# A change to a kernel

A Trainium2 kernel in Tile. Each change is traced through the code before it is run; then its result is given, and at the end why.

## The inputs

From the reference program:

~~~python
D_MODEL = 1024
BATCH = 1
SEQ = 4096
DEPTH = 1
D_HYENA = 768
D_LRU = 768
D_MIX = D_HYENA + D_LRU
N_HYENA_GROUPS = 12
N_LRU_HEADS = 12
LRU_HEAD_DIM = D_LRU // N_LRU_HEADS
D_IN = 4 * D_HYENA + 2 * D_LRU
HYENA_SHORT_CONV = 3
LRU_CONV = 4
FILTER_EMB_DIM = 33
FILTER_BANDS = (FILTER_EMB_DIM - 1) // 2
FILTER_HIDDEN = 64
FILTER_TARGET = 1e-2
FAST_DECAY_PCT = 0.3
SLOW_DECAY_PCT = 1.5
MIN_DECAY = math.log(FILTER_TARGET) / FAST_DECAY_PCT
MAX_DECAY = math.log(FILTER_TARGET) / SLOW_DECAY_PCT
LRU_C = 8.0
EPS = 1e-6
kernel_name = "hymba_hyena_rglru_bidir_block"
_drawn_inputs = setup_inputs
def setup_inputs(seed: int = 0) -> dict:
    key = jax.random.key(seed)
    ks = iter(jax.random.split(key, 40))
    f32 = jnp.float32
    def nrm(shape, scale):
        return jax.random.normal(next(ks), shape, f32) * scale
    x = jax.random.normal(next(ks), (BATCH, SEQ, D_MODEL), f32)
    a_c = jax.random.uniform(next(ks), (DEPTH, 2, D_LRU), f32, 0.9, 0.999)
    a_base = a_c ** (1.0 / LRU_C)
    lru_lam = jnp.log(a_base) - jnp.log1p(-a_base)
    return {
        "x": x,
        "norm_g": 1.0 + nrm((DEPTH, D_MODEL), 0.02),
        "w_in": nrm((DEPTH, D_MODEL, D_IN), D_MODEL ** -0.5),
        "hy_conv_w": nrm((DEPTH, HYENA_SHORT_CONV, 3 * D_HYENA), HYENA_SHORT_CONV ** -0.5),
        "hy_conv_b": nrm((DEPTH, 3 * D_HYENA), 0.02),
        "flt_w1": nrm((DEPTH, FILTER_EMB_DIM, FILTER_HIDDEN), FILTER_EMB_DIM ** -0.5),
        "flt_b1": nrm((DEPTH, FILTER_HIDDEN), 0.02),
        "flt_f1": 1.0 + nrm((DEPTH, FILTER_HIDDEN), 0.02),
        "flt_w2": nrm((DEPTH, FILTER_HIDDEN, FILTER_HIDDEN), FILTER_HIDDEN ** -0.5),
        "flt_b2": nrm((DEPTH, FILTER_HIDDEN), 0.02),
        "flt_f2": 1.0 + nrm((DEPTH, FILTER_HIDDEN), 0.02),
        "flt_w3": nrm((DEPTH, FILTER_HIDDEN, FILTER_HIDDEN), FILTER_HIDDEN ** -0.5),
        "flt_b3": nrm((DEPTH, FILTER_HIDDEN), 0.02),
        "flt_f3": 1.0 + nrm((DEPTH, FILTER_HIDDEN), 0.02),
        "flt_w4": nrm((DEPTH, FILTER_HIDDEN, 2 * D_HYENA), FILTER_HIDDEN ** -0.5),
        "hy_skip": nrm((DEPTH, D_HYENA), 0.5),
        "lru_conv_w": nrm((DEPTH, LRU_CONV, D_LRU), LRU_CONV ** -0.5),
        "lru_conv_b": nrm((DEPTH, D_LRU), 0.02),
        "lru_wa": nrm((DEPTH, 2, N_LRU_HEADS, LRU_HEAD_DIM, LRU_HEAD_DIM), LRU_HEAD_DIM ** -0.5),
        "lru_ba": nrm((DEPTH, 2, D_LRU), 0.02),
        "lru_wx": nrm((DEPTH, 2, N_LRU_HEADS, LRU_HEAD_DIM, LRU_HEAD_DIM), LRU_HEAD_DIM ** -0.5),
        "lru_bx": nrm((DEPTH, 2, D_LRU), 0.02),
        "lru_lam": lru_lam,
        "hy_out_g": 1.0 + nrm((DEPTH, D_HYENA), 0.02),
        "lru_out_g": 1.0 + nrm((DEPTH, D_LRU), 0.02),
        "w_out": nrm((DEPTH, D_MIX, D_MODEL), D_MIX ** -0.5),
        "final_g": 1.0 + nrm((D_MODEL,), 0.02),
    }
def setup_inputs(seed=0):
    import zlib
    import numpy as np
    out = dict(_drawn_inputs(seed))
    spreads = {}
    factors = {'norm_g': 3.19,
     'hy_conv_b': 4.44,
     'flt_b1': 8.0,
     'flt_f1': 8.0,
     'flt_b2': 8.0,
     'flt_f2': 8.0,
     'flt_b3': 8.0,
     'flt_f3': 64.0,
     'lru_ba': 25.488,
     'lru_bx': 23.331,
     'hy_out_g': 35.928,
     'lru_out_g': 33.237,
     'final_g': 7.85}
    for name, (base, spread) in spreads.items():
        noise = np.random.default_rng([zlib.crc32(name.encode()), seed]).standard_normal(out[name].shape)
        drawn = base * np.exp(spread * noise) if base else spread * noise
        out[name] = __import__('jax').numpy.asarray(drawn.astype(out[name].dtype))
    for name, factor in factors.items():
        out[name] = (out[name] * factor).astype(out[name].dtype)
    return out
~~~

## The kernel

This version passes the check below. Parts that the changes do not touch are left out, as marked.

~~~python
import itertools
import math
from contextlib import ExitStack
import numpy as np
import concourse.bass as bass
import concourse.tile as tile
from concourse import mybir
from concourse.masks import make_identity
from concourse._compat import with_exitstack
F32 = mybir.dt.float32
F32R = mybir.dt.float32r
AF = mybir.ActivationFunctionType
ALU = mybir.AluOpType
PSUM = bass.MemoryType.PSUM
DRAM = bass.MemoryType.DRAM
P = 128
L = 4096
D = 1024
C = 768
CB = C // P
KT = D // P
TC = 512
KH = 2
NR = 3
NE = 3
NO = 8
LEAD = 3
NCH = L // TC
NX = 9
S1 = 1.0
S2 = 1.0
X1 = 10
X2 = 16
S3 = 1.6
WU = 0.5
WM = 0.27
WI = 2.2
AHEAD = 3
EPS = 1e-6
TWO_PI = 2.0 * math.pi
# ... lines 41 to 43 left out
MAGIC = 1.5 * 2.0 ** 23
PI_LO = 3.1415925
def shape_constants():
# ... lines 47 to 49 left out
    bands = np.linspace(1e-4, 15, 16, dtype=f)
    ang = (w[:, None] * bands[None, :]).astype(f).astype(np.float64)
    z = np.concatenate([t[:, None], np.cos(ang), -np.sin(ang)], 1).astype(f)
    zf = np.zeros((P, L), f)
    zf[:33] = z.T
    zf[64:97, 1:] = z[:0:-1].T
    tn = np.zeros((P, 64), f)
    tn[:64] = -t.reshape(64, 64)
    trev = np.ones(L, f)
    trev[1:] = t[:0:-1]
    tn[64:] = -trev.reshape(64, 64)
    lo, hi = math.log(1e-2) / 0.3, math.log(1e-2) / 1.5
    absd = np.abs(np.linspace(lo, hi, C, dtype=f))[None, :]
    pp = np.arange(128)[:, None].astype(np.float64)
    k1 = np.arange(64)[None, :].astype(np.float64)
    fa = np.zeros((128, 128))
# ... lines 66 to 69 left out
    tb = np.zeros((128, 65, 128))
    ib = np.zeros((128, 65, 128))
    for k in range(65):
        th = TWO_PI * ((j[:, None] * (k + 128 * j[None, :])) % 8192) / 8192
        c, s = np.cos(th), np.sin(th)
        if k == 0 or k == 64:
            r = 0 if k == 0 else 64
            tb[r:r + 64, k, :64] = c
            tb[r:r + 64, k, 64:] = -s
        else:
            tb[:64, k, :64] = c
            tb[:64, k, 64:] = -s
            tb[64:, k, :64] = s
            tb[64:, k, 64:] = c
        wre = np.concatenate([c.T, s.T], 1)
        wim = np.concatenate([-s.T, c.T], 1)
# ... lines 86 to 88 left out
        if k == 64:
            wre = np.concatenate([np.zeros((64, 64)), c.T], 1)
            wim = np.concatenate([np.zeros((64, 64)), -s.T], 1)
        ib[:64, k], ib[64:, k] = wre, wim
    p64 = np.arange(64)[None, :].astype(np.float64)
    kk = np.arange(64)[:, None].astype(np.float64)
    fi = np.zeros((128, 64))
    fi[:64] = 2 * np.cos(TWO_PI * kk * p64 / 128) / 8192
    fi[0] = 1.0 / 8192
    fi[64:] = -2 * np.sin(TWO_PI * kk * p64 / 128) / 8192
    fi[64] = np.cos(math.pi * p64[0]) / 8192
    return dict(c_zf=zf, c_tn=tn, c_absd=absd.astype(f), c_fa=fa.astype(f), c_tb=tb.astype(f),
                c_ib=ib.astype(f), c_fi=fi.astype(f))
@with_exitstack
def tile_hymba_block(ctx: ExitStack, tc: tile.TileContext, a: dict, out: bass.AP, dbg=None):
    nc = tc.nc
    dram = ctx.enter_context(tc.tile_pool(name="dram", bufs=1, space=DRAM))
    cst = ctx.enter_context(tc.tile_pool(name="cst", bufs=1))
    xs = [[dram.tile([P, KH, TC], F32, name=f"xs{n}_{h}") for h in range(KT // KH)] for n in range(NCH)]
    xb_d = [dram.tile([P, L], F32, name=f"xbd{b}") for b in range(CB)]
    ut_d = dram.tile([L, C], F32, name="utd")
    x0_d = [dram.tile([P, L], F32, name=f"x0d{b}") for b in range(CB)]
    yt_d = dram.tile([L, C], F32, name="ytd")
    yl_d = [dram.tile([P, L], F32, name=f"yld{b}") for b in range(CB)]
    yf_d = [dram.tile([P, L], F32, name=f"yfd{b}") for b in range(CB)]
    s_d = [dram.tile([2, CB, P, TC], F32, name=f"sd{n}") for n in range(NCH)]
    ef_d = dram.tile([2, 64, 64, C], F32, name="efd")
    eu_d = dram.tile([2, 64, 64, C], F32, name="eud")
    ey_d = dram.tile([2, 64, 64, C], F32, name="eyd")
    ident = cst.tile([P, P], F32, name="ident")
    make_identity(nc, ident)
    identr = cst.tile([P, P], F32R, name="identr")
    nc.vector.tensor_copy(identr, ident)
    def flip(dst, src):
        nc.tensor.transpose(dst.bitcast(F32R), src, identr)
    ones = cst.tile([P, 1], F32, name="ones")
    nc.vector.memset(ones, 1.0)
    epsb = cst.tile([P, 1], F32, name="epsb")
    nc.vector.memset(epsb, EPS)
    rn = cst.tile([P, CB], F32, name="rn")
    main = ctx.enter_context(tc.tile_pool(name="main", bufs=1))
    psm = ctx.enter_context(tc.tile_pool(name="psm", bufs=1, space=PSUM))
    psctx = ExitStack()
    pcfg = dict(pool=psctx.enter_context(tc.tile_pool(name="psa", bufs=1, space=PSUM)), aux=2, hi=0)
    right = ExitStack()
    xpool = right.enter_context(tc.tile_pool(name="xpool", bufs=1, side="right"))
    NW = 8
    def mm_ps():
        return psm.tile([P, TC], F32, name="mm", bufs=2)
    def aux_ps():
        return pcfg["pool"].tile([P, 2, 512], F32, name="aux", bufs=pcfg["aux"])
# ... lines 140 to 149 left out
    def load_params(gi, eng):
        rows = xpool.tile([P, KT, P], F32, name="s4", bufs=2)[:, 0, :]
        nc.vector.memset(rows, 0.0)
        cols = cst.tile([P, P], F32, name=f"cols{gi}")
        r0 = 0
        for name, src, n in groups[gi]:
# ... lines 156 to 160 left out
        ps = aux_ps()[:, 0, 0:P]
        nc.tensor.transpose(ps, rows, ident)
        nc.vector.tensor_copy(cols, ps)
    def prm(name, i):
        t, c0 = par[name]
        return t[:, c0 + i:c0 + i + 1]
    half_b = cst.tile([P, 24], F32, name="half_b")
    sp4 = cst.tile([P, 12], F32, name="sp4")
    nsp4 = cst.tile([P, 12], F32, name="nsp4")
    fb = cst.tile([P, 3], F32, name="fb")
    def derived_params():
# ... lines 172 to 174 left out
        t = lambda n: cst.tile([P, 12], F32, name="sp_" + n)
# ... lines 176 to 195 left out
    x0w = cst.tile([P, 24], F32, name="x0w")
    def scale_x0_conv():
        hcw, c0 = par["hcw"]
        for k in range(3):
            nc.vector.tensor_tensor(x0w[:, 6 * k:6 * k + 6], hcw[:, c0 + 18 * k + 6:c0 + 18 * k + 12], rn, ALU.mult)
        hcb, c0 = par["hcb"]
        nc.vector.tensor_tensor(x0w[:, 18:24], hcb[:, c0 + 6:c0 + 12], rn, ALU.mult)
    halo = cst.tile([P, 24, 3], F32, name="halo")
    nc.gpsimd.memset(halo, 0.0)
    def split_x(raw):
        x = xpool.tile([P, 2, TC], F32R, name="x", bufs=NX)
        if pcfg["hi"] == 0:
            nc.gpsimd.tensor_copy(x[:, 0], raw)
        else:
            nc.scalar.activation(x[:, 0], raw, AF.Copy)
        nc.vector.tensor_tensor(x[:, 1], raw, x[:, 0].bitcast(F32), ALU.subtract)
        return x
    def phase_x():
        tiles = []
        with tc.tile_pool(name="xp", bufs=1, side="right") as xp:
            for n in range(NCH):
                xt = [xp.tile([P, D], F32, name="xt", bufs=4) for _ in range(4)]
                ss = xp.tile([P, 2, 4], F32, name="ss", bufs=2)
                for q in range(4):
                    t0 = n * TC + q * P
                    nc.sync.dma_start(xt[q], a["x"][0, t0:t0 + P, :])
                    for h in range(2):
                        sq = pcfg["pool"].tile([P, TC], F32, name="xt", bufs=1)
                        nc.scalar.activation(sq, xt[q][:, h * TC:(h + 1) * TC], AF.Square, accum_out=ss[:, h, q:q + 1])
                rt = xp.tile([P, 4], F32, name="rt", bufs=2)
# ... lines 226 to 228 left out
                for q in range(4):
                    nc.vector.tensor_scalar(xt[q], xt[q], rt[:, q:q + 1], None, op0=ALU.mult)
                chunk = []
                for kt in range(KT):
                    ps = pcfg["pool"].tile([P, TC], F32, name="xt", bufs=1)
                    for q in range(4):
                        nc.tensor.transpose(ps[:, q * P:(q + 1) * P], xt[q][:, kt * P:(kt + 1) * P], ident)
                    g = prm("ng", kt)
                    if kt % KH == 0:
                        raw = xpool.tile([P, KH, TC], F32, name="xraw", bufs=NR)
                    nc.scalar.activation(raw[:, kt % KH], ps, AF.Copy, scale=g)
                    chunk.append(split_x(raw[:, kt % KH]))
                    if kt % KH == KH - 1:
                        nc.sync.dma_start(xs[n][kt // KH], raw)
                yield chunk
    def load_x(n):
        chunk = []
        for h in range(KT // KH):
            raw = xpool.tile([P, KH, TC], F32, name="xraw", bufs=NR)
            nc.sync.dma_start(raw, xs[n][h])
            chunk += [split_x(raw[:, i]) for i in range(KH)]
        return chunk
    def load_w(e, i):
        stg = xpool.tile([P, KT, P], F32, name="s4", bufs=2)
        nc.sync.dma_start(stg, a["w_in"][0][:, e * P:(e + 1) * P].rearrange("(k p) e -> p k e", p=P))
        if i >= NW and "wx" not in pcfg:
            pcfg["wx"] = right.enter_context(tc.tile_pool(name="wx", bufs=1, side="right"))
        w = main.tile([P, 2, KT, P], F32R, name="w", bufs=NW) if i < NW else \
            pcfg["wx"].tile([P, 2, KT, P], F32R, name="w", bufs=2)
        nc.vector.tensor_copy(w[:, 0], stg)
        nc.vector.tensor_tensor(w[:, 1], stg, w[:, 0].bitcast(F32), ALU.subtract)
        return w
    def inproj(passes, chunks):
        nxt = next(chunks)
        wt = [load_w(e, i) for i, e in enumerate(passes[0])]
        for pi, es in enumerate(passes):
            after = passes[pi + 1] if pi + 1 < len(passes) else []
            wn = []
            for n in range(NCH):
                x = nxt
                for i, (e, w) in enumerate(zip(es, wt)):
                    if i == AHEAD and n + 1 < NCH:
                        nxt = next(chunks) if pi == 0 else load_x(n + 1)
                    if i == AHEAD and n + 1 == NCH and after:
                        nxt = load_x(0)
                    ps = mm_ps()
                    for kt in range(KT):
                        nc.tensor.matmul(ps, lhsT=w[:, 0, kt, :], rhs=x[kt][:, 0], start=kt == 0, stop=False)
                        nc.tensor.matmul(ps, lhsT=w[:, 0, kt, :], rhs=x[kt][:, 1], start=False, stop=False)
                        nc.tensor.matmul(ps, lhsT=w[:, 1, kt, :], rhs=x[kt][:, 0], start=False, stop=kt == KT - 1)
                    consume(n, e, ps)
                    if n + 1 == NCH:
                        if i == 0:
                            next(chunks, None)
                        wn += [load_w(f, i + k) for k, f in enumerate(after[i:] if i + 1 == len(es) else after[i:i + 1])]
                    yield
            wt = wn
    def conv(n, hi, ps, w, b):
        K = len(w)
        last = n == NCH - 1
        R = xpool.tile([P, TC + 8], F32, name="raw", bufs=2)
        nc.gpsimd.tensor_copy(R[:, 0:K - 1], halo[:, hi, 0:K - 1])
        nc.scalar.activation(R[:, K - 1:K - 1 + TC], ps, AF.Copy)
        if last:
            nc.gpsimd.memset(R[:, K - 1 + TC:TC + 2 * K - 3], 0.0)
        else:
            nc.gpsimd.tensor_copy(halo[:, hi, 0:K - 1], R[:, TC:TC + K - 1])
        skip = K - 2 if n == 0 else 0
        N = TC + (K - 2 if last else 0)
        y = xpool.tile([P, TC + 8], F32, name="cv", bufs=3)
        if pcfg["hi"] == 0:
            nc.gpsimd.tensor_scalar(y[:, :N], R[:, 0:N], w[0], b, op0=ALU.mult, op1=ALU.add)
        else:
            nc.scalar.activation(y[:, :N], R[:, 0:N], AF.Identity, scale=w[0], bias=b)
        for k in range(1, K):
            nc.vector.scalar_tensor_tensor(y[:, :N], R[:, k:k + N], w[k], y[:, :N], op0=ALU.mult, op1=ALU.add)
        return y, skip, N, n * TC - (K - 2)
    def store_conv(res, dst):
        y, skip, N, t0 = res
        nc.sync.dma_start(dst[:, t0 + skip:t0 + N], y[:, skip:N])
    hold = {}
    def store_u(b, res):
        y, skip, N, t0 = res
        dst = ut_d[:, b * P:(b + 1) * P]
        ps = pcfg["pool"].tile([P, 4, P], F32, name="tp", bufs=1)
        for q in range(4):
            nc.tensor.transpose(ps[:, q, :], y[:, q * P:(q + 1) * P], ident)
        th = xpool.tile([P, 4, P], F32, name="ut", bufs=2)
        nc.scalar.activation(th, ps, AF.Copy)
        if skip:
            nc.sync.dma_start(dst[0:P - 1], th[1:, 0, :])
            nc.sync.dma_start(dst[P - 1:4 * P - 1].rearrange("(q t) c -> t q c", t=P), th[:, 1:, :])
        else:
            nc.sync.dma_start(dst[t0:t0 + TC].rearrange("(q t) c -> t q c", t=P), th)
        if N > TC:
            ps = pcfg["pool"].tile([P, 4, P], F32, name="tp", bufs=1)
            nc.tensor.transpose(ps[0:1, 0, :], y[:, TC:TC + 1], ident)
            th = xpool.tile([P, 4, P], F32, name="ut", bufs=2)
            nc.scalar.activation(th[0:1, 0], ps[0:1, 0], AF.Copy)
            nc.sync.dma_start(dst[L - 1:L], th[0:1, 0])
    def consume(n, e, ps):
        if 24 <= e < 30:
            i = e - 24
            store_conv(conv(n, 18 + i, ps, [prm("lcw", 6 * k + i) for k in range(4)], prm("lcb", i)), xb_d[i])
        elif e < 18:
            if 6 <= e < 12:
                r = conv(n, e, ps, [x0w[:, 6 * k + e - 6:6 * k + e - 5] for k in range(3)], x0w[:, 12 + e:13 + e])
            else:
                r = conv(n, e, ps, [prm("hcw", 18 * k + e) for k in range(3)], prm("hcb", e))
            if e < 6:
                hold[e] = r
            elif e < 12:
                store_conv(r, x0_d[e - 6])
            else:
                y, N = r[0], r[2]
                nc.vector.tensor_tensor(y[:, :N], y[:, :N], hold.pop(e - 12)[0][:, :N], ALU.mult)
                store_u(e - 12, r)
        else:
            g = xpool.tile([P, TC + 8], F32, name="cv", bufs=3)
            nc.scalar.activation(g[:, :TC], ps, AF.Silu)
            r, i = (0, e - 18) if e < 24 else (1, e - 30)
            nc.sync.dma_start(s_d[n][r, i], g[:, :TC])
    def phase_lru():
        T = 1024
        NT = L // T
        with tc.tile_pool(name="lru", bufs=1) as lp:
            for b in range(CB):
                wg = lp.tile([P, 4, P], F32, name="wg")
# ... lines 357 to 362 left out
                for d in range(2):
# ... lines 364 to 367 left out
                    for pair in (order[0:2], order[2:4]):
                        part = []
                        for n in pair:
                            sl = slice(n * T, (n + 1) * T)
                            xb = lp.tile([P, T], F32, name="xb", bufs=2)
                            nc.sync.dma_start(xb, xb_d[b][:, sl])
                            aa = lp.tile([P, T], F32, name="aa", bufs=3)
                            bb = lp.tile([P, T], F32, name="bb", bufs=3)
                            th = lp.tile([P, T], F32, name="th", bufs=2)
                            m2 = lp.tile([P, T], F32, name="m2", bufs=2)
                            for gi, t in enumerate((th, bb)):
                                ps = aux_ps()
                                for h in range(2):
                                    nc.tensor.matmul(ps[:, h], lhsT=wg[:, 2 * d + gi, :], rhs=xb[:, h * 512:(h + 1) * 512],
                                                     start=True, stop=True)
                                nc.scalar.activation(t, ps.rearrange("p h t -> p (h t)"), AF.Tanh, scale=0.5,
                                                     bias=half_b[:, 12 * gi + c:12 * gi + c + 1])
                            nc.scalar.activation(aa, th, AF.Exp, scale=col(nsp4), bias=col(nsp4))
                            nc.scalar.activation(th, th, AF.Tanh, scale=col(sp4), bias=col(sp4))
                            nc.vector.tensor_tensor(m2, aa, aa, ALU.mult)
                            nc.vector.scalar_tensor_tensor(m2, m2, 1.0, th, op0=ALU.add, op1=ALU.mult)
                            nc.vector.scalar_tensor_tensor(bb, bb, 1.0, xb, op0=ALU.add, op1=ALU.mult)
                            part.append((n, sl, aa, bb, m2))
                            yield
                        for _, _, _, _, m2 in part:
                            nc.scalar.activation(m2, m2, AF.Sqrt, scale=0.25)
                        for n, sl, aa, bb, m2 in part:
# ... lines 395 to 398 left out
                            if d == 0:
                                ini = 0.0 if prev is None else prev[:, T - 1:T]
                                nc.vector.tensor_tensor_scan(bb, aa, bb, ini, op0=ALU.mult, op1=ALU.add)
                                nc.sync.dma_start(yf_d[b][:, sl], bb)
                            else:
                                hf = lp.tile([P, T], F32, name="hf", bufs=1)
                                nc.sync.dma_start(hf, yf_d[b][:, sl])
                                ini = 0.0 if prev is None else prev[:, 0:1]
                                nc.vector.tensor_tensor_scan(bb[:, ::-1], aa[:, ::-1], bb[:, ::-1], ini,
                                                             op0=ALU.mult, op1=ALU.add)
                                nc.gpsimd.tensor_tensor(hf, hf, bb, ALU.add)
                                nc.sync.dma_start(yl_d[b][:, sl], hf)
                            prev = bb
                        yield
    def split(dst, src):
        nc.scalar.activation(dst[:, 0], src, AF.Copy)
        nc.vector.tensor_tensor(dst[:, 1], src, dst[:, 0].bitcast(F32), ALU.subtract)
    def mm3(ps, lhs, rhs):
        for h in range(2):
            for i, (x, y) in enumerate(((0, 0), (0, 1), (1, 0))):
                nc.tensor.matmul(ps[:, h, :NH], lhsT=lhs[:, x], rhs=rhs[:, y, h * NH:(h + 1) * NH], start=i == 0, stop=i == 2)
    NH = 384
    def hv(t):
        return t[:, :, 0:NH]
    def cv2(t):
        return t.rearrange("p (h c) -> p h c", h=2)
    def phase_filter():
        with ExitStack() as st:
            hid = []
            for i in range(2):
                t = st.enter_context(tc.tile_pool(name=f"hid{i}", bufs=1)).tile([P, 2048], F32, name=f"hid{i}")
                nc.sync.dma_start(t, a["c_zf"][:, i * 2048:(i + 1) * 2048])
                hid.append(t)
            yield
            with tc.tile_pool(name="flm", bufs=1) as fm:
                T = 1024
                for li, (nm, kk_) in enumerate((("w1", 33), ("w2", 64), ("w3", 64))):
                    wb = fm.tile([P, P], F32, name="b" + nm)
                    nc.vector.memset(wb, 0.0)
                    nc.sync.dma_start(wb[0:kk_, 0:64], a["flt_" + nm][0])
                    nc.sync.dma_start(wb[64:64 + kk_, 64:], a["flt_" + nm][0])
                    for n in range(L // T):
                        hc = hid[n // 2][:, n % 2 * T:(n % 2 + 1) * T]
                        ps = aux_ps()
                        for q in range(2):
                            nc.tensor.matmul(ps[:, q], lhsT=wb, rhs=hc[:, q * 512:(q + 1) * 512], start=True, stop=True)
                        ar = fm.tile([P, T], F32, name="ar", bufs=2)
                        nc.scalar.activation(ar, ps.rearrange("p h t -> p (h t)"), AF.Identity, scale=prm(f"f{li + 1}", 0),
                                             bias=fb[:, li:li + 1])
                        kk = fm.tile([P, T], F32, name="kk", bufs=2)
# ... lines 449 to 456 left out
            fw = st.enter_context(tc.tile_pool(name="flt", bufs=1))
            w4 = fw.tile([P, 2, C], F32R, name="w4")
            w4f = fw.tile([P, C], F32, name="win", bufs=2)
# ... lines 460 to 462 left out
            absd = fw.tile([P, C], F32, name="absd")
            nc.sync.dma_start(absd, a["c_absd"].partition_broadcast(P)[:, 0, :])
            tn = fw.tile([P, 64], F32, name="tn")
            nc.sync.dma_start(tn, a["c_tn"])
            faf = fw.tile([P, C], F32, name="win", bufs=2)[:, 0:P]
            nc.sync.dma_start(faf, a["c_fa"])
            fa = fw.tile([P, 2, P], F32R, name="fa")
            split(fa, faf)
            lhs = []
            for i in range(2):
                t = fw.tile([P, 2, 64], F32, name=f"lh{i}")
                nc.gpsimd.memset(t, 0.0)
                lhs.append(t)
            acc = fw.tile([P, C], F32, name="acc")
# ... lines 477 to 479 left out
            for j in list(range(1, 64)) + [0]:
# ... lines 481 to 485 left out
                lr = fw.tile([P, 2, P], F32R, name="lr", bufs=2)
# ... lines 487 to 489 left out
                win = fw.tile([P, C], F32, name="win", bufs=2)
# ... lines 491 to 493 left out
                kw = fw.tile([P, C], F32, name="kw", bufs=3)
# ... lines 495 to 497 left out
                if j == 0:
# ... lines 499 to 503 left out
                    skr = fw.tile([P, C], F32, name="win", bufs=2)[0:1]
# ... lines 505 to 510 left out
                kr = fw.tile([P, 2, C], F32R, name="kr", bufs=1)
# ... lines 512 to 517 left out
    def phase_u():
        JB = 2
        with tc.tile_pool(name="uu", bufs=1) as up:
            f0 = up.tile([P, P], F32, name="f0")
            nc.sync.dma_start(f0[0:64], a["c_fa"][0:64])
            nc.sync.dma_start(f0[64:], a["c_fa"][0:64])
            fu = up.tile([P, 2, P], F32R, name="fu")
            nc.vector.tensor_copy(fu[:, 0], f0)
            nc.vector.tensor_tensor(fu[:, 1], f0, fu[:, 0].bitcast(F32), ALU.subtract)
            ev = eu_d.rearrange("r k j c -> (r k) j c")
            uv = ut_d.rearrange("(p j) c -> p j c", j=64)
            for g in range(64 // JB):
                ui = up.tile([64, JB, C], F32, name="uin", bufs=3)
                nc.sync.dma_start(ui, uv[:, g * JB:(g + 1) * JB, :])
                t = up.tile([P, JB, C], F32R, name="ut", bufs=2)
                nc.vector.tensor_copy(t[0:64], ui)
                nc.vector.tensor_tensor(t[64:], ui, t[0:64].bitcast(F32), ALU.subtract)
                stg = up.tile([P, JB, C], F32, name="ustg", bufs=3)
                for j in range(JB):
                    ps = aux_ps()
                    for h in range(2):
                        for w in range(2):
                            nc.tensor.matmul(ps[:, h, :NH], lhsT=fu[:, w], rhs=t[:, j, h * NH:(h + 1) * NH],
                                             start=w == 0, stop=w == 1)
                    nc.scalar.activation(cv2(stg[:, j]), hv(ps), AF.Copy)
                nc.sync.dma_start(ev[:, g * JB:(g + 1) * JB, :], stg)
                yield WU
    sgn = cst.tile([P, 1], F32, name="sgn")
    nc.vector.memset(sgn[0:64], -1.0)
    nc.vector.memset(sgn[64:], 1.0)
    def phase_mid():
        with tc.tile_pool(name="mid", bufs=1) as mp:
            def load(src, s, name):
                t = mp.tile([P, C], F32, name=name, bufs=3)
                nc.sync.dma_start(t, src[:, s].rearrange("r j c -> r j c"))
                return t
            def tabs(k):
                r = []
                for nm in ("c_tb", "c_ib"):
                    t = mp.tile([P, P], F32, name=nm, bufs=3)
                    nc.sync.dma_start(t, a[nm][:, k, :])
                    r.append(t)
                return r
            def dft(w, t):
                ps = aux_ps()
                for h in range(2):
                    nc.tensor.matmul(ps[:, h, :NH], lhsT=w, rhs=t[:, h * NH:(h + 1) * NH], start=True, stop=True)
                return hv(ps)
            def spectrum(ef, eu, tb):
                ph = dft(tb, ef)
                ha = mp.tile([P, C], F32, name="ha", bufs=2)
                hb = mp.tile([P, C], F32, name="hb", bufs=2)
                nc.scalar.activation(cv2(ha)[0:64], ph[0:64], AF.Copy)
                nc.vector.tensor_copy(cv2(ha)[64:], ph[0:64])
                nc.scalar.activation(cv2(hb)[64:], ph[64:], AF.Copy)
                nc.scalar.activation(cv2(hb)[0:64], ph[64:], AF.Copy)
                pu = dft(tb, eu)
                us = mp.tile([P, C], F32, name="us", bufs=2)
                nc.scalar.activation(cv2(us)[0:64], pu[64:], AF.Copy)
                nc.vector.tensor_copy(cv2(us)[64:], pu[0:64])
                r = mp.tile([P, C], F32, name="r", bufs=2)
                nc.vector.tensor_tensor(cv2(r), pu, cv2(ha), ALU.mult)
                nc.gpsimd.tensor_tensor(us, us, hb, ALU.mult)
                nc.vector.scalar_tensor_tensor(r, us, sgn, r, op0=ALU.mult, op1=ALU.add)
                return r
            def inverse(terms, s):
                ps = aux_ps()
                for h in range(2):
                    for m, (w, t) in enumerate(terms):
                        nc.tensor.matmul(ps[:, h, :NH], lhsT=w, rhs=t[:, h * NH:(h + 1) * NH], start=m == 0,
                                         stop=m == len(terms) - 1)
                o = mp.tile([P, C], F32, name="o", bufs=2)
                nc.scalar.activation(cv2(o), hv(ps), AF.Copy)
                nc.sync.dma_start(ey_d[:, s].rearrange("r j c -> r j c"), o)
            pend = None
            for k in range(64):
                ef, eu = load(ef_d, k, "ef"), load(eu_d, k, "eu")
                terms = []
                for kk in ((0, 64) if k == 0 else (k,)):
                    tb, ib = tabs(kk)
                    terms.append((ib, spectrum(ef, eu, tb)))
                    yield WM
                if pend is not None:
                    inverse(*pend)
                yield WM
                pend = (terms, k)
            inverse(*pend)
    def phase_iy():
        with tc.tile_pool(name="iy", bufs=1) as ip:
            fz = ip.tile([P, 2, P], F32, name="fz")
            nc.vector.memset(fz, 0.0)
            for i in range(2):
                nc.sync.dma_start(fz[:, i, 64 * i:64 * i + 64], a["c_fi"])
            fi = ip.tile([P, 2, 2, P], F32R, name="fi")
            nc.vector.tensor_copy(fi[:, 0], fz)
            nc.vector.tensor_tensor(fi[:, 1], fz, fi[:, 0].bitcast(F32), ALU.subtract)
            ev = ey_d.rearrange("r k j c -> (r k) j c")
            yv = yt_d.rearrange("(p j) c -> j p c", j=64)
            for g in range(32):
                e = ip.tile([P, 2, C], F32, name="e", bufs=NE)
                nc.sync.dma_start(e, ev[:, 2 * g:2 * g + 2, :])
                es = ip.tile([P, 2, 2, C], F32R, name="es", bufs=2)
                nc.scalar.activation(es[:, 0], e, AF.Copy)
                nc.vector.tensor_tensor(es[:, 1], e, es[:, 0].bitcast(F32), ALU.subtract)
                ps = aux_ps()
                for h in range(2):
                    m = 0
                    for i in range(2):
                        for fp, ep in ((0, 0), (0, 1), (1, 0)):
                            nc.tensor.matmul(ps[:, h, :NH], lhsT=fi[:, fp, i], rhs=es[:, ep, i, h * NH:(h + 1) * NH],
                                             start=m == 0, stop=m == 5)
                            m += 1
                o = ip.tile([P, C], F32, name="yo", bufs=3)
                nc.scalar.activation(cv2(o), hv(ps), AF.Copy)
                for i in range(2):
                    nc.sync.dma_start(yv[2 * g + i], o[64 * i:64 * i + 64])
                yield WI
    def phase_out():
        T = 256
        NM = L // T
        with tc.tile_pool(name="oa", bufs=1) as oa, tc.tile_pool(name="ob", bufs=1, side="right") as ob:
            os_ = {}
            wos = {}
            gfin = []
            def load_wo(i):
                stg = oa.tile([P, D], F32, name="ostg", bufs=1)
                nc.sync.dma_start(stg, a["w_out"][0, i * P:(i + 1) * P, :])
                g = prm("hog", i) if i < CB else prm("log", i - CB)
                w = (main.tile([P, 2, KT, P], F32R, name="w", bufs=NW) if len(wos) < NW
                     else ob.tile([P, 2, KT, P], F32R, name=f"w{i}")).rearrange("p h k e -> p h (k e)")
                nc.scalar.activation(w[:, 0], stg, AF.Copy, scale=g)
                nc.vector.scalar_tensor_tensor(w[:, 1], stg, g, w[:, 0].bitcast(F32), op0=ALU.mult, op1=ALU.subtract)
                wos[i] = w
            def prepare(m, r):
                sl = slice(m * T, (m + 1) * T)
                if m not in os_:
                    os_[m] = []
                    for q in range(2):
                        o = ob.tile([P, D], F32, name="o", bufs=NO)
                        nc.sync.dma_start(o, a["x"][0, m * T + q * P:m * T + (q + 1) * P, :])
                        os_[m].append(o)
                S = oa.tile([P, CB, T], F32, name="S", bufs=2)
                t0 = m * T % TC
                nc.sync.dma_start(S, s_d[m * T // TC][r].rearrange("i p t -> p i t")[:, :, t0:t0 + T])
                y = oa.tile([P, CB, T], F32, name="y", bufs=2)
                for b in range(CB):
                    nc.sync.dma_start(y[:, b, :], (x0_d, yl_d)[r][b][:, sl])
                if r == 0:
                    for q in range(2):
                        yt = ob.tile([P, C], F32R, name="yt", bufs=3)
                        nc.sync.dma_start(yt.bitcast(F32), yt_d[m * T + q * P:m * T + (q + 1) * P, :])
                        for h in range(2):
                            ps = mm_ps()[:, :NH].rearrange("p (b t) -> p b t", t=P)
                            for b in range(3):
                                flip(ps[:, b], yt[:, (3 * h + b) * P:(3 * h + b + 1) * P])
                            v = y[:, 3 * h:3 * h + 3, q * P:(q + 1) * P]
                            nc.vector.tensor_tensor(v, ps, v, ALU.mult)
                nc.vector.tensor_tensor(S, S, y, ALU.mult)
                nc.scalar.activation(y, y, AF.Square)
                A = oa.tile([P, 2, CB, T], F32R, name="A", bufs=2)
                nc.scalar.activation(A[:, 0], S, AF.Copy)
                nc.vector.tensor_tensor(A[:, 1], S, A[:, 0].bitcast(F32), ALU.subtract)
                sy = ob.tile([P, T], F32, name="sy", bufs=2)
                nc.vector.tensor_reduce(sy, y.rearrange("p b t -> p t b"), axis=mybir.AxisListType.X, op=ALU.add)
                pss = mm_ps()[:, 0:2]
                for q in range(2):
                    nc.tensor.matmul(pss[:, q:q + 1], lhsT=sy[:, q * P:(q + 1) * P], rhs=ones, start=True, stop=True)
                rr = ob.tile([P, 2], F32, name="rr", bufs=4)
                nc.scalar.activation(rr, pss, AF.Sqrt, scale=1.0 / C, bias=epsb)
                nc.vector.reciprocal(rr, rr)
                return A, rr
            def project(m, r, A, rr):
                for q in range(2):
                    ps = aux_ps()
                    for h in range(2):
                        sl = slice(h * 512, (h + 1) * 512)
                        for b in range(CB):
                            w = wos[r * CB + b]
                            ht, lt = A[:, 0, b, q * P:(q + 1) * P], A[:, 1, b, q * P:(q + 1) * P]
                            nc.tensor.matmul(ps[:, h], lhsT=ht, rhs=w[:, 0, sl], start=b == 0, stop=False)
                            nc.tensor.matmul(ps[:, h], lhsT=ht, rhs=w[:, 1, sl], start=False, stop=False)
                            nc.tensor.matmul(ps[:, h], lhsT=lt, rhs=w[:, 0, sl], start=False, stop=b == CB - 1)
# ... lines 700 to 702 left out
            def finish(m):
                for q, o in enumerate(os_.pop(m)):
                    sq = ob.tile([P, D], F32, name="osq", bufs=2)
                    fs = ob.tile([P, 1], F32, name="fs", bufs=4)
                    nc.scalar.activation(sq, o, AF.Square, accum_out=fs)
                    nc.scalar.activation(fs, fs, AF.Sqrt, scale=1.0 / D, bias=epsb)
                    nc.vector.reciprocal(fs, fs)
                    nc.vector.scalar_tensor_tensor(sq, o, fs, gfin[0], op0=ALU.mult, op1=ALU.mult)
                    nc.sync.dma_start(out[0, m * T + q * P:m * T + (q + 1) * P, :], sq)
# ... lines 712 to 717 left out
            for i, t in enumerate(tasks):
                nxt = prepare(*tasks[i + 1]) if i + 1 < len(tasks) else None
                if i == 0:
                    for j in range(CB):
                        load_wo(j)
                    gfin.append(ob.tile([P, D], F32, name="gfin"))
# ... lines 724 to 729 left out
    def weave(*streams):
        st = [[g, n, 0.0] for g, n in streams]
        while st:
            x = min(st, key=lambda v: v[2] / v[1])
            try:
                w = next(x[0])
                x[2] += 1.0 if w is None else w
            except StopIteration:
                st.remove(x)
    proj = inproj([[24, 25, 26, 27, 28, 29] + uvp(0), uvp(1) + uvp(2) + uvp(3) + uvp(4) + uvp(5),
                   list(range(6, 12)) + [18, 19, 20], [21, 22, 23] + list(range(30, 36))], phase_x())
    flt = phase_filter()
    load_params(0, nc.gpsimd)
    for _ in range(4):
        next(proj)
# ... lines 745 to 747 left out
    weave((itertools.islice(proj, 20), 20), (itertools.islice(flt, 12), 12))
    weave((itertools.islice(proj, 40 + X1), 40 + X1), (flt, 32 * 1.6 * S1))
    scale_x0_conv()
    weave((itertools.islice(proj, 80 + X2 - X1), 80 + X2 - X1), (phase_lru(), 72 * S2))
    psctx.close()
    pcfg.update(pool=psctx.enter_context(tc.tile_pool(name="psb", bufs=1, space=PSUM)), aux=3, hi=1)
    weave((proj, 144 - X2), (itertools.chain(phase_u(), phase_mid(), phase_iy()), (32 * WU + 129 * WM + 32 * WI) * S3))
    right.close()
    phase_out()
    psctx.close()
    if dbg:
        for name, dst in dbg.items():
            src = dict(x0=x0_d, xb=xb_d, yl=yl_d)[name]
            for b in range(CB):
                nc.sync.dma_start(dst[b * P:(b + 1) * P], src[b])
_INS = ['x', 'norm_g', 'w_in', 'hy_conv_w', 'hy_conv_b', 'flt_w1', 'flt_b1', 'flt_f1', 'flt_w2', 'flt_b2', 'flt_f2',
        'flt_w3', 'flt_b3', 'flt_f3', 'flt_w4', 'hy_skip', 'lru_conv_w', 'lru_conv_b', 'lru_wa', 'lru_ba', 'lru_wx',
        'lru_bx', 'lru_lam', 'hy_out_g', 'lru_out_g', 'w_out', 'final_g']
def kernel(**inputs):
# ... lines 767 to 772 left out
    for name, v in given.items():
        arrays[f"in_{name}_dram"] = v
        args[name] = nc.dram_tensor(f"in_{name}_dram", v.shape, mybir.dt.from_np(v.dtype), kind="ExternalInput").ap()
    out = nc.dram_tensor("out_0_dram", (1, L, D), F32, kind="ExternalOutput").ap()
    with tile.TileContext(nc, schedule_with_timeline_sim=True) as tc:
        tile_hymba_block(tc, args, out)
    r = _run(nc, [arrays], core_ids=[0])
    return r.results[0]["out_0_dram"]
~~~

## The check

Each version is built for the chip and then run in the instruction-level simulator with its race detector on. The run must end, and the outputs must be finite and agree with the reference within bounds. A version can fail by a data race, a semaphore race, a deadlock, NaN or inf, wrong values, a read of memory that it has not written, or a refusal by the build. The simulator fills memory that was never written with NaN and refuses most reads of bytes that still belong to an earlier tile. Tile gives a tile its slot at its first write; tiles of one tag take their slots in the order in which the code first writes them, while other ready work may be reordered; a deadlock over slots is found when the kernel is built.

## Change 1, to the kernel above

~~~diff
--- before.py
+++ after.py
@@ -29,7 +29,7 @@
 NX = 9
 S1 = 1.0
 S2 = 1.0
-X1 = 10
+X1 = 14
 X2 = 16
 S3 = 1.6
 WU = 0.5
@@ -97,8 +97,7 @@
     fi[0] = 1.0 / 8192
     fi[64:] = -2 * np.sin(TWO_PI * kk * p64 / 128) / 8192
     fi[64] = np.cos(math.pi * p64[0]) / 8192
-    return dict(c_zf=zf, c_tn=tn, c_absd=absd.astype(f), c_fa=fa.astype(f), c_tb=tb.astype(f),
-                c_ib=ib.astype(f), c_fi=fi.astype(f))
+    return dict(c_zf=zf, c_tn=tn, c_absd=absd.astype(f), c_fa=fa.astype(f), c_tabs=np.stack([tb, ib], 2).astype(f), c_fi=fi.astype(f))
 @with_exitstack
 def tile_hymba_block(ctx: ExitStack, tc: tile.TileContext, a: dict, out: bass.AP, dbg=None):
     nc = tc.nc
@@ -117,10 +116,6 @@
     ey_d = dram.tile([2, 64, 64, C], F32, name="eyd")
     ident = cst.tile([P, P], F32, name="ident")
     make_identity(nc, ident)
-    identr = cst.tile([P, P], F32R, name="identr")
-    nc.vector.tensor_copy(identr, ident)
-    def flip(dst, src):
-        nc.tensor.transpose(dst.bitcast(F32R), src, identr)
     ones = cst.tile([P, 1], F32, name="ones")
     nc.vector.memset(ones, 1.0)
     epsb = cst.tile([P, 1], F32, name="epsb")
@@ -248,13 +243,15 @@
             nc.sync.dma_start(raw, xs[n][h])
             chunk += [split_x(raw[:, i]) for i in range(KH)]
         return chunk
+    wx = {}
     def load_w(e, i):
         stg = xpool.tile([P, KT, P], F32, name="s4", bufs=2)
         nc.sync.dma_start(stg, a["w_in"][0][:, e * P:(e + 1) * P].rearrange("(k p) e -> p k e", p=P))
-        if i >= NW and "wx" not in pcfg:
-            pcfg["wx"] = right.enter_context(tc.tile_pool(name="wx", bufs=1, side="right"))
+        if i >= NW and i not in wx:
+            wx[i] = ExitStack()
+            pcfg[i] = wx[i].enter_context(tc.tile_pool(name=f"wx{i}", bufs=1, side="right"))
         w = main.tile([P, 2, KT, P], F32R, name="w", bufs=NW) if i < NW else \
-            pcfg["wx"].tile([P, 2, KT, P], F32R, name="w", bufs=2)
+            pcfg[i].tile([P, 2, KT, P], F32R, name="w", bufs=1)
         nc.vector.tensor_copy(w[:, 0], stg)
         nc.vector.tensor_tensor(w[:, 1], stg, w[:, 0].bitcast(F32), ALU.subtract)
         return w
@@ -282,6 +279,8 @@
                             next(chunks, None)
                         wn += [load_w(f, i + k) for k, f in enumerate(after[i:] if i + 1 == len(es) else after[i:i + 1])]
                     yield
+            for i in [i for i in wx if i >= NW + 1]:
+                wx.pop(i).close()
             wt = wn
     def conv(n, hi, ps, w, b):
         K = len(w)
@@ -313,7 +312,7 @@
         ps = pcfg["pool"].tile([P, 4, P], F32, name="tp", bufs=1)
         for q in range(4):
             nc.tensor.transpose(ps[:, q, :], y[:, q * P:(q + 1) * P], ident)
-        th = xpool.tile([P, 4, P], F32, name="ut", bufs=2)
+        th = xpool.tile([P, KT, P], F32, name="s4", bufs=2)[:, 0:4]
         nc.scalar.activation(th, ps, AF.Copy)
         if skip:
             nc.sync.dma_start(dst[0:P - 1], th[1:, 0, :])
@@ -323,7 +322,7 @@
         if N > TC:
             ps = pcfg["pool"].tile([P, 4, P], F32, name="tp", bufs=1)
             nc.tensor.transpose(ps[0:1, 0, :], y[:, TC:TC + 1], ident)
-            th = xpool.tile([P, 4, P], F32, name="ut", bufs=2)
+            th = xpool.tile([P, KT, P], F32, name="s4", bufs=2)[:, 0:4]
             nc.scalar.activation(th[0:1, 0], ps[0:1, 0], AF.Copy)
             nc.sync.dma_start(dst[L - 1:L], th[0:1, 0])
     def consume(n, e, ps):
@@ -401,7 +400,7 @@
                                 nc.vector.tensor_tensor_scan(bb, aa, bb, ini, op0=ALU.mult, op1=ALU.add)
                                 nc.sync.dma_start(yf_d[b][:, sl], bb)
                             else:
-                                hf = lp.tile([P, T], F32, name="hf", bufs=1)
+                                hf = lp.tile([P, T], F32, name="hf", bufs=2)
                                 nc.sync.dma_start(hf, yf_d[b][:, sl])
                                 ini = 0.0 if prev is None else prev[:, 0:1]
                                 nc.vector.tensor_tensor_scan(bb[:, ::-1], aa[:, ::-1], bb[:, ::-1], ini,
@@ -413,10 +412,11 @@
     def split(dst, src):
         nc.scalar.activation(dst[:, 0], src, AF.Copy)
         nc.vector.tensor_tensor(dst[:, 1], src, dst[:, 0].bitcast(F32), ALU.subtract)
-    def mm3(ps, lhs, rhs):
+    def mm3(ps, lhs, rhs, first=True, last=True):
         for h in range(2):
             for i, (x, y) in enumerate(((0, 0), (0, 1), (1, 0))):
-                nc.tensor.matmul(ps[:, h, :NH], lhsT=lhs[:, x], rhs=rhs[:, y, h * NH:(h + 1) * NH], start=i == 0, stop=i == 2)
+                nc.tensor.matmul(ps[:, h, :NH], lhsT=lhs[:, x], rhs=rhs[:, y, h * NH:(h + 1) * NH],
+                                 start=first and i == 0, stop=last and i == 2)
     NH = 384
     def hv(t):
         return t[:, :, 0:NH]
@@ -547,21 +547,23 @@
     nc.vector.memset(sgn[64:], 1.0)
     def phase_mid():
         with tc.tile_pool(name="mid", bufs=1) as mp:
-            def load(src, s, name):
-                t = mp.tile([P, C], F32, name=name, bufs=3)
-                nc.sync.dma_start(t, src[:, s].rearrange("r j c -> r j c"))
+            def load(src, s, name, eng):
+                t = mp.tile([P, 2, C], F32R, name=name, bufs=2)
+                raw = t[:, 1].bitcast(F32)
+                nc.sync.dma_start(raw, src[:, s].rearrange("r j c -> r j c"))
+                nc.scalar.activation(t[:, 0], raw, AF.Copy)
+                eng.tensor_tensor(t[:, 1], raw, t[:, 0].bitcast(F32), ALU.subtract)
                 return t
             def tabs(k):
-                r = []
-                for nm in ("c_tb", "c_ib"):
-                    t = mp.tile([P, P], F32, name=nm, bufs=3)
-                    nc.sync.dma_start(t, a[nm][:, k, :])
-                    r.append(t)
-                return r
+                t = mp.tile([P, 2, 2, P], F32R, name="tabs", bufs=2)
+                raw = mp.tile([P, 2, P], F32, name="traw", bufs=2)
+                nc.sync.dma_start(raw, a["c_tabs"][:, k])
+                nc.gpsimd.tensor_copy(t[:, 0], raw)
+                nc.gpsimd.tensor_tensor(t[:, 1], raw, t[:, 0].bitcast(F32), ALU.subtract)
+                return t[:, :, 0], t[:, :, 1]
             def dft(w, t):
                 ps = aux_ps()
-                for h in range(2):
-                    nc.tensor.matmul(ps[:, h, :NH], lhsT=w, rhs=t[:, h * NH:(h + 1) * NH], start=True, stop=True)
+                mm3(ps, w, t)
                 return hv(ps)
             def spectrum(ef, eu, tb):
                 ph = dft(tb, ef)
@@ -572,26 +574,26 @@
                 nc.scalar.activation(cv2(hb)[64:], ph[64:], AF.Copy)
                 nc.scalar.activation(cv2(hb)[0:64], ph[64:], AF.Copy)
                 pu = dft(tb, eu)
-                us = mp.tile([P, C], F32, name="us", bufs=2)
+                us = mp.tile([P, C], F32, name="us", bufs=1)
                 nc.scalar.activation(cv2(us)[0:64], pu[64:], AF.Copy)
                 nc.vector.tensor_copy(cv2(us)[64:], pu[0:64])
-                r = mp.tile([P, C], F32, name="r", bufs=2)
+                r = mp.tile([P, C], F32, name="r", bufs=3)
                 nc.vector.tensor_tensor(cv2(r), pu, cv2(ha), ALU.mult)
                 nc.gpsimd.tensor_tensor(us, us, hb, ALU.mult)
                 nc.vector.scalar_tensor_tensor(r, us, sgn, r, op0=ALU.mult, op1=ALU.add)
-                return r
+                rs = mp.tile([P, 2, C], F32R, name="rs", bufs=2)
+                split(rs, r)
+                return rs
             def inverse(terms, s):
                 ps = aux_ps()
-                for h in range(2):
-                    for m, (w, t) in enumerate(terms):
-                        nc.tensor.matmul(ps[:, h, :NH], lhsT=w, rhs=t[:, h * NH:(h + 1) * NH], start=m == 0,
-                                         stop=m == len(terms) - 1)
-                o = mp.tile([P, C], F32, name="o", bufs=2)
+                for m, (w, t) in enumerate(terms):
+                    mm3(ps, w, t, m == 0, m == len(terms) - 1)
+                o = mp.tile([P, C], F32, name="r", bufs=3)
                 nc.scalar.activation(cv2(o), hv(ps), AF.Copy)
                 nc.sync.dma_start(ey_d[:, s].rearrange("r j c -> r j c"), o)
             pend = None
             for k in range(64):
-                ef, eu = load(ef_d, k, "ef"), load(eu_d, k, "eu")
+                ef, eu = load(ef_d, k, "ef", nc.vector), load(eu_d, k, "eu", nc.gpsimd)
                 terms = []
                 for kk in ((0, 64) if k == 0 else (k,)):
                     tb, ib = tabs(kk)
@@ -601,6 +603,9 @@
                     inverse(*pend)
                 yield WM
                 pend = (terms, k)
+                if k == 0:
+                    inverse(*pend)
+                    pend = None
             inverse(*pend)
     def phase_iy():
         with tc.tile_pool(name="iy", bufs=1) as ip:
@@ -636,6 +641,8 @@
         T = 256
         NM = L // T
         with tc.tile_pool(name="oa", bufs=1) as oa, tc.tile_pool(name="ob", bufs=1, side="right") as ob:
+            identr = ob.tile([P, P], F32R, name="identr")
+            nc.vector.tensor_copy(identr, ident)
             os_ = {}
             wos = {}
             gfin = []
@@ -669,7 +676,7 @@
                         for h in range(2):
                             ps = mm_ps()[:, :NH].rearrange("p (b t) -> p b t", t=P)
                             for b in range(3):
-                                flip(ps[:, b], yt[:, (3 * h + b) * P:(3 * h + b + 1) * P])
+                                nc.tensor.transpose(ps[:, b].bitcast(F32R), yt[:, (3 * h + b) * P:(3 * h + b + 1) * P], identr)
                             v = y[:, 3 * h:3 * h + 3, q * P:(q + 1) * P]
                             nc.vector.tensor_tensor(v, ps, v, ALU.mult)
                 nc.vector.tensor_tensor(S, S, y, ALU.mult)
@@ -752,6 +759,7 @@
     psctx.close()
     pcfg.update(pool=psctx.enter_context(tc.tile_pool(name="psb", bufs=1, space=PSUM)), aux=3, hi=1)
     weave((proj, 144 - X2), (itertools.chain(phase_u(), phase_mid(), phase_iy()), (32 * WU + 129 * WM + 32 * WI) * S3))
+    wx.pop(NW).close()
     right.close()
     phase_out()
     psctx.close()
~~~

### Trace

1. The diff in order.
   - `X1` 10→14 moves the split between two weaves.
   - `c_tb` and `c_ib` become `c_tabs`, shape (128,65,2,128).
   - `identr` moves from `cst` to `ob`, and `flip` is inlined.
   - The single `wx` pool (two slots) becomes pools `wx8` and `wx9`, one slot each, on the right side.
   - A loop after the chunk loop of each pass closes the pools with `i >= NW + 1`.
   - `store_u` takes its staging tile from tag `s4`.
   - `hf` gets two slots.
   - `mm3` gains `first` and `last`.
   - `phase_mid` splits its operands into F32R pairs, `us` has one slot, `r` has three shared with `o`, `rs` is new, and `inverse` for k=0 runs at once.
   - `wx.pop(NW).close()` comes before `right.close()`.

2. `X1`. The yields add up to 4+20+54+82+128 = 288 = 8×36, so the passes hold 8, 10, 9 and 9 blocks and end at 64, 144, 216 and 288. Blocks 6 to 11, which read `x0w`, start after 144. `scale_x0_conv()` runs at 78, after `flt` is exhausted. `store_u` runs only before 144, while pool "psa" with tag `tp` is open until 160. This closes.

3. `c_tabs`. `np.stack([tb, ib], 2)` indexed `[:, k]` gives [128,2,128], the shape of `raw`. In `t`, axis 1 is high/low and axis 2 is tb/ib, so `t[:, :, 0]` is the tb pair that `lhs[:, x]` indexes. The argument plumbing in `kernel` is left out.

4. `load`. Is the low half destroyed before the high half reads it? `raw` is `t[:, 1].bitcast(F32)`. The DMA writes it, ScalarE copies it to `t[:, 0]`, and then `eng.tensor_tensor(t[:, 1], raw, ...)` rewrites it element for element in place. Tile sees all of these on one tile and orders them. GpSimd touches only SBUF here. The bytes that the matmul reads as F32R were last written by an F32R-typed output.

5. PSUM flags in `inverse`. Each `ps[:, h]` is a 512-word bank, and 384 words are used. With two terms at k=0, bank h gets start only at `m == 0, i == 0`, and stop at `m == 1, i == 2`. The Trainium skill's PSUM page says the first matmul's flag clears the whole bank on its quadrants. The two halves are in different banks, so neither start harms the other group.

6. Do slots in `phase_mid` deadlock?
   - k=0 holds two `tabs` and two `rs`. Its `inverse` is emitted before k=1 asks for a third.
   - k=1 leaves one pending. k=2 takes the second `tabs` and `rs`, then emits `inverse` for k=1.
   - The middle trips alternate the same way, and after k=63 the last `inverse(*pend)` runs with a real pair.
   - Tag `r` rotates r, r, o at k=0, only r at k=1, and r, o from k=2 on. Each `r` ends at its `split` and each `o` at its DMA.
   - `us` with one slot ends at the combine that fills `r`.
   No cycle appears.

7. `s4`. `th` is `[:, 0:4]` of [P,8,128], hence [P,4,128], matching `ps`. Its last reads are the output DMAs. A `load_w` staging tile ends at the two VectorE reads, which wait for a weight slot whose matmuls are emitted earlier. Nothing is circular.

8. `wx`, pass 0. In the last chunk, `next(chunks, None)` at i=0 ends `phase_x` and closes `xp`. At i=7, `after[7:]` is three blocks, loaded with indices 7, 8 and 9. `wx8` then `wx9` open above `xpool`, and their tiles are appended to `wn`. The stack order is sound.

9. Who reads the `wx9` tile, and is its pool open then? After the yield at 64 the generator resumes, leaves the chunk loop and runs `for i in [i for i in wx if i >= NW + 1]: wx.pop(i).close()`. `wx` holds 8 and 9, so pool `wx9` is closed. The next line is `wt = wn`, with `wn[9]` the tile of that closed pool. Pass 1 (yields 65 to 144) then runs its tenth block with `lhsT=w[:, 0, kt, :]` on that tile, eight times. The close comes one pass early. Pass 2 has nine blocks, so index 9 is never reopened.

10. Does another pool take those bytes meanwhile? The tile is 2·8·128·4 = 8192 bytes.
   - Right side: `x` 36864 + `xraw` 12288 + `s4` 8192 + `raw` 4160 + `cv` 6240 = 67744, plus 8192 for `wx8`.
   - Left side during the LRU: `main` 65536; `lru` 2048+8192+12288+12288+8192+8192+8192 = 59392; `cst` roughly 2.7 KiB from its named tiles.
   With the 8192 of `wx9` the total is about 206.9 KiB of about 208. So `lru` probably does not cover the bytes, though the left-out tiles make the figure uncertain. `mid` covers them: 12+12+4+2+6+6+3+9+12 = 66 KiB, which only fits without `wx9`, but its code comes after pass 1.

11. What closes the read in step 9? No printed line does. The tile has been given back before its first matmul, and its contents survive only if the release is held until accessors traced after the close. Otherwise the reads hit memory that no longer belongs to this tile.

12. The rest. `wx.pop(NW).close()` finds key 8 and closes it before `xpool`, in stack order. `identr` is written in `ob` before `prepare` uses it, and the removed `cst` copy balances its 512 bytes. The second `hf` slot only loosens a wait.

13. Weighing. Everything closes except the early close of `wx9`, which happens on every schedule and leaves a whole pass of reads from a returned tile. The likeliest first report is a refused read of memory not owned by the tile. A pass remains possible if release follows the last accessor, since no overlapping pool clearly opens during pass 1.

Verdict before the run: it reads memory that it has not written, or goes out of bounds (chance of passing: 32 in 100).

### Result

The version passed the check.

## Why change 1 passed

A near version deadlocked:

~~~text
DeadlockException: Deadlock detected!
Tile traw_12233 (needed by I-12234, InstDMACopy from kernel.py::560) is waiting for a slot of tag 'traw' (without tag= or offset=, a tile's tag is its name) of pool 'mid' (bufs=2); all of that tag's slots are held by traw_12121, traw_12180.
Tile ef_12224 (needed by I-12225, InstDMACopy from kernel.py::553) is waiting for a slot of tag 'ef' (without tag= or offset=, a tile's tag is its name) of pool 'mid' (bufs=2); all of that tag's slots are held by ef_12112, ef_12171.
[cut]
~~~

From that version to this one:

~~~diff
--- before.py
+++ after.py
@@ -575,5 +575,5 @@
                 nc.scalar.activation(cv2(hb)[0:64], ph[64:], AF.Copy)
                 pu = dft(tb, eu)
-                us = mp.tile([P, C], F32, name="us", bufs=2)
+                us = mp.tile([P, C], F32, name="us", bufs=1)
                 nc.scalar.activation(cv2(us)[0:64], pu[64:], AF.Copy)
                 nc.vector.tensor_copy(cv2(us)[64:], pu[0:64])
@@ -582,5 +582,5 @@
                 nc.gpsimd.tensor_tensor(us, us, hb, ALU.mult)
                 nc.vector.scalar_tensor_tensor(r, us, sgn, r, op0=ALU.mult, op1=ALU.add)
-                rs = mp.tile([P, 2, C], F32R, name="rs", bufs=1)
+                rs = mp.tile([P, 2, C], F32R, name="rs", bufs=2)
                 split(rs, r)
                 return rs
@@ -604,4 +604,7 @@
                 yield WM
                 pend = (terms, k)
+                if k == 0:
+                    inverse(*pend)
+                    pend = None
             inverse(*pend)
     def phase_iy():
~~~

The tightest place is k=0 in `phase_mid`, which makes two terms. Each term keeps a `tabs` tile and an `rs` tile until `inverse` reads them, and `tabs` has two slots, so k=1 needs a third.

The near version emitted `inverse` for k=0 only after k=1's `spectrum`. Its `aux` tile therefore came after k=1's two `dft` tiles in tag order. Those need k=1's `tabs`, which needs a slot that only this `inverse` frees. That is a cycle, whether `rs` has one slot or two.

The message fits. `traw_12233` waits on `traw_12121` and `traw_12180`, and the `ef` ids have the same gaps, 59 and 53. The extra 6 equals the second term's six matmuls in k=0's `inverse`, so the holders are likely k=1 and k=2, with k=1's copy into `tabs` stuck. The rest is cut.

`if k == 0:` with `inverse(*pend)` now places that `aux` tile before k=1's. Afterwards one term is pending and one is being built, so two slots suffice. `rs` with two slots also lets both k=0 terms exist together; `rs` at one slot with the early `inverse` was not run. The deciding rule is slot order within a tag plus the code's order; the message shows the stall.

On a chip. No chip run of this version is shown, and a pass in the simulator leaves that open.

The trace in hindsight. The forecast was wrong. Step 11 went wrong: "No printed line does." It treated `wx.pop(i).close()` as returning the tile of index 9 before its matmuls, without evidence that closing a pool ends a tile that later code still reads. The early close is real and stands in the passing version, yet no read was refused. The run does not show whether the release waited for the last accessor or nothing took the bytes.

Step 10's own sums already pointed that way: `lru` beside the 8192 bytes totals about 206.9 KiB of about 208, and `mid` comes after pass 1. It skipped the filter pools, live for the first yields of pass 1; their printed tiles (`hid` 16384 bytes plus about 38 KB) are smaller than `lru`, so the sum still leaves room.

Step 6 reached the real risk and its line, "Its `inverse` is emitted before k=1 asks for a third", but omitted the `aux` order that makes the alternative a cycle.

To carry over. When a pipelined loop has one trip with an extra term, count the slots that trip holds against `bufs`, and check whether the freeing reader's PSUM tile comes after tiles of the same tag that need those slots. An early pool close is not by itself a fault for a tile that later code still reads.
